# A change to a kernel

A Trainium2 kernel in raw Bass. Each change is traced through the code before it is run; then its result is given, and at the end why.

## The inputs

From the reference program:

~~~python
D_MODEL = 1024
BATCH = 1
SEQ = 512
DEPTH = 2
HEAD_DIM = 64
A_WIDTH = D_MODEL // 2
A_HEADS = A_WIDTH // HEAD_DIM
CHUNK = 128
B_WIDTH = D_MODEL // 2
CONV_WIDTH = 31
IN_WIDTH = 2 * A_WIDTH + 2 * B_WIDTH
ATTN_HEADS = D_MODEL // HEAD_DIM
DILATED_PATTERNS = ((128, 1), (512, 4), (2048, 16))
BLOCK = 128
ROPE_THETA = 10000.0
D_FF = 2816
FFN_CONV_WIDTH = 3
EPS = 1e-6
NEG = -1e30
NSA_Q_HEADS = 6
NSA_KV_HEADS = 2
NSA_HPG = NSA_Q_HEADS // NSA_KV_HEADS
NSA_WIDTH = NSA_Q_HEADS * HEAD_DIM
N_BRANCH = 3
NSA_KV_COLS = N_BRANCH * 2 * NSA_KV_HEADS * HEAD_DIM
CMP_BLOCK = 32
CMP_STRIDE = 16
CMP_HIDDEN = 64
SEL_BLOCK = 64
SEL_TOP_N = 16
WINDOW = 512
FORCE_SCORE = 1.0e4
GLA_HEADS = 6
GLA_DK = 32
GLA_DV = 64
GLA_WIDTH = GLA_HEADS * GLA_DV
GLA_GATE_RANK = 16
GLA_GATE_NORM = 16.0
GLA_CHUNK = 64
POOL_WINDOWS = (2, 4, 8, 16)
POOL_GROUPS = 4
POOL_GROUP = 64
POOL_WIDTH = POOL_GROUPS * POOL_GROUP
MIX_WIDTH = NSA_WIDTH + GLA_WIDTH + POOL_WIDTH
D_FF_2 = 4 * D_MODEL
def setup_inputs(seed=0):
    out = dict(first_inputs(seed))
    for name, value in second_inputs(seed + 1).items():
        if name != "x":
            out[name + "_2"] = value
    return out
def setup_inputs(seed=0):
    import zlib
    import numpy as np
    out = dict(_drawn_inputs(seed))
    spreads = {}
    factors = {'even_norm_g': 2.928,
     'even_b_in': 2.966,
     'even_v_ln_g': 8.0,
     'even_v_ln_b': 8.0,
     'even_b_s': 5.792,
     'even_conv_ln_g': 4.707,
     'even_conv_ln_b': 5.315,
     'odd_norm_g': 8.0,
     'ffn_norm_g': 2.909,
     'ffn_conv_b': 2.888,
     'cmp_pos_2': 22.687,
     'gla_b_gate_2': 8.0,
     'gla_norm_g_2': 23.32,
     'pool_scale_2': 22.406,
     'cmp_w1_2': 2.687}
    for name, (base, spread) in spreads.items():
        noise = np.random.default_rng([zlib.crc32(name.encode()), seed]).standard_normal(out[name].shape)
        drawn = base * np.exp(spread * noise) if base else spread * noise
        out[name] = jnp.asarray(drawn.astype(out[name].dtype))
    for name, factor in factors.items():
        out[name] = (out[name] * factor).astype(out[name].dtype)
    return out
~~~

## The kernel

This version passes the check below. Parts that the changes do not touch are left out, as marked.

~~~python
from contextlib import ExitStack
import numpy as np
import concourse.bass as bass
from concourse import mybir
F32 = mybir.dt.float32
F32R = mybir.dt.float32r
I32 = mybir.dt.int32
ALU = mybir.AluOpType
ACT = mybir.ActivationFunctionType
AX = mybir.AxisListType
P = 128
T = 512
TT = T // P
D = 1024
# ... lines 15 to 17 left out
HC = HALF // P
TAPS = 31
# ... lines 20 to 23 left out
FC = FF // P
# ... lines 25 to 27 left out
HD = 64
PAIRS = D // P
# ... lines 30 to 40 left out
SCORE_SCALE = HD ** -0.5
# ... lines 42 to 46 left out
GLA_DK, GLA_DV = 32, 64
GK = 3 * GLA_DK
# ... lines 49 to 54 left out
F_DOWN = [F_UP[0] + 2 * FC, 0]
O_QKV = F_DOWN[0] + FC
O_OUT = O_QKV + 3 * PAIRS
# ... lines 58 to 72 left out
VEC_COLS = 0
for _n, _w in VECS:
    VEC_AT[_n] = VEC_COLS
    VEC_COLS += _w
VEC_EVEN = VEC_AT["odd_norm_g"]
TABLES = [("identity", P), ("ones", P), ("eps", 2), ("swap2", P), ("cumulate", P), ("head_mean", P),
          ("dilated", T), ("causal", T), ("cos", T), ("sin", T), ("cos2", T), ("sin2", T),
          ("cmp_mask", TT * N_CMP), ("inv_count", 2 * POOL_PAD),
          ("inv_window", 2), ("bias_row", 1), ("gla_mask", P)]
TAB_AT = {}
TAB_COLS = 0
for _n, _w in TABLES:
# ... lines 85 to 90 stand in the diff
ADD = {n: 2 * HC + (FIRST + 1) * i for i, n in enumerate(f"ln{a}_{l}" for l in range(DEPTH2) for a in (1, 2))}
ORDER = (2, 3, 4, 5, 6, 7, 0, 1)
CENT = {n: 2 * HC + DC * i for i, n in enumerate(ADD)}
PART = {n: 1 + 2 * i for i, n in enumerate(ADD)}
NORM, _at = {}, 0
for _i, (_n, _w) in enumerate([("even", DC), ("v", HC), ("conv", HC), ("f0", DC), ("odd", DC), ("f1", DC), ("final", DC)]
# ... lines 97 to 103 left out
H_FILL = {n: DC * i for i, n in enumerate(
    ["even", "even_out", "f0", "odd", "f1"] + [f"{a}{l}" for l in range(DEPTH2) for a in ("in", "out", "up")])}
XR = {n: DC * i for i, n in enumerate(
    ["f0", "odd", "f1", "final"] + [f"{a}{l}" for l in range(DEPTH2) for a in ("ln1_", "half", "ln2_")])}
def z_bank(s):
    return (s + (s >= Z_OG)) % 2
def make_tables():
    t = {}
    i = np.arange(P)
    t["identity"] = np.eye(P)
# ... lines 114 to 116 left out
    half, half2 = HD // 2, 8
    for base in (0, HD):
# ... lines 119 to 129 left out
    cos2, sin2 = np.ones((HD, T)), np.zeros((HD, T))
# ... lines 131 to 136 left out
    t["head_mean"] = ((i[:, None] // HD) == (i[None, :] // HD)) / HD
# ... lines 138 to 143 left out
    last = CMP_STRIDE * np.arange(N_CMP)[None, None, :] + CMP_BLOCK - 1
    t["cmp_mask"] = np.where(last <= token, 0.0, BIG).reshape(P, TT * N_CMP)
    count, window = np.zeros((P, 2, POOL_PAD)), np.zeros((P, 2))
    for g, w in enumerate((2, 4, 8, 16)):
        rows = slice(HD * (g % 2), HD * (g % 2) + HD)
# ... lines 149 to 152 left out
    return np.concatenate([np.asarray(t[n], np.float32).reshape(P, w) for n, w in TABLES], axis=1)
def program(nc, wstream, xt, vecs, tables, spatial_w, spatial_b, gate_w, pool_w, cmp_w1, cmp_w2, cmp_p, out):
    with ExitStack() as ctx:
        def sb(name, shape, dt=F32, scope=ctx):
            return scope.enter_context(nc.sbuf_tensor(name, shape, dt))
# ... lines 158 to 174 stand in the diff
        def tab(name):
            at, w = TAB_AT[name]
            return TAB[:, at:at + w]
        with ExitStack() as even:
# ... lines 179 to 182 left out
            U = sb("U", [P, HC, T], scope=even)
            V = sb("V", [P, HC, T], scope=even)
            VTOK = sb("VTOK", [P, TT, HALF], scope=even)
            WS = sb("WS", [P, 2 * HC, P], scope=even)
            BS = sb("BS", [P, HC, P], scope=even)
            MIX = sb("MIX", [P, 2, T], scope=even)
            Y = sb("Y", [P, DC, T], scope=even)
            ZE = sb("ZE", [P, 2, T], scope=even)
# ... lines 191 to 196 stand in the diff
        ACCS = NBF[:, 0:2, :]
        SG = NBF[:, 2, :]
# ... lines 199 to 208 stand in the diff
            RT = sb("RT", [P, 2, T], scope=odd)
            QS = sb("QS", [P, 2, T], F32R, scope=odd)
            KS = sb("KS", [P, 2, T], F32R, scope=odd)
            KL = sb("KL", [P, T], F32R, scope=odd)
            VT = sb("VT", [P, TT, P], scope=odd)
            PB = sb("PB", [P, 2, 1280], scope=odd)
            PT = sb("PT", [P, 2, 1280], scope=odd)
# ... lines 216 to 223 stand in the diff
            AT = sb("AT", [P, 2, T], scope=mixer)
            GW = sb("GW", [RANK + 1, 2 * GK], scope=mixer)
            PW = sb("PW", [P, 2, P], scope=mixer)
            W2 = sb("W2", [P, 2, P], scope=mixer)
# ... lines 228 to 248 left out
            with ExitStack() as compress:
                W1 = sb("W1", [P, 2, CMP_BLOCK, HD], scope=compress)
# ... lines 251 to 261 left out
        Z_KH = ((Z_KW, Z_VW), (Z_TILES + 3, Z_TILES + 4))
        Z_KL = (Z_KS, Z_KW)
        MIX_CHUNKS = [("nsa", 0), ("nsa", 1), ("pool", 0), ("pool", 1), ("nsa", 2), ("gla", 0), ("gla", 1), ("gla", 2)]
        def mixed(c):
# ... lines 266 to 271 stand in the diff
            MH2 = sb("MH2", [P, F2H, T], F32R, scope=ffn2)
            ML2 = sb("ML2", [P, F2H, T], F32R, scope=ffn2)
        w_loaded = [sem("w_loaded0"), sem("w_loaded1")]
        w_hi = sem("w_hi")
        w_lo = sem("w_lo")
        tile_done = sem("tile_done")
# ... lines 278 to 310 left out
        f_conv = sem("f_conv")
        f_silu = sem("f_silu")
        f_mid = sem("f_mid")
        f_mhi = sem("f_mhi")
# ... lines 315 to 320 stand in the diff
        o_turn = sem("o_turn")
        o_vt = sem("o_vt")
        o_hi = sem("o_hi")
        o_lo = sem("o_lo")
# ... lines 325 to 393 left out
        COL_AT = {0: 0, 1: 512, 3: 896, 2: 1024}
# ... lines 395 to 398 left out
        def _(sp):
# ... lines 400 to 403 left out
            sp.dma_start(VEC[:, 0:VEC_EVEN], vecs[:, 0:VEC_EVEN]).then_inc(c_loaded, 16)
            load_x(0)
            sp.dma_start(TAB[:, 0:TAB_EVEN], tables[:, 0:TAB_EVEN]).then_inc(c_loaded, 16)
# ... lines 407 to 411 left out
            sp.dma_start(VEC[:, VEC_EVEN:], vecs[:, VEC_EVEN:]).then_inc(r_loaded, 16)
            sp.dma_start(TAB[:, TAB_EVEN:], tables[:, TAB_EVEN:]).then_inc(r_loaded, 16)
# ... lines 414 to 422 left out
        def _(pool):
# ... lines 424 to 428 left out
            for l in range(DEPTH2):
                pool.wait_ge(tile_done, L_IN[l])
                for dst, src in ((GW, gate_w), (PW, pool_w), (W2, cmp_w2), (CP, cmp_p), (W1, cmp_w1)):
                    pool.dma_start(dst[:], src[l]).then_inc(m_loaded, 16)
# ... lines 433 to 459 left out
        def _(act):
            def split_hi(i, c, first=False):
                b = c % 2
                act.wait_ge(w_loaded[b], 16 * (i + c // 2 + 1))
                if not first:
                    act.wait_ge(tile_done, 2 * i + c - 1)
                act.activation(WH[:, b, :], RAW[:, b, :], ACT.Copy).then_inc(w_hi, 1)
# ... lines 467 to 473 left out
            def root(nm, bank, width):
# ... lines 475 to 477 left out
                act.activation(STD[:], PS[:, bank, :], ACT.Sqrt, scale=1.0 / width, bias=eps).then_inc(n_std, 1)
            def rows_hi(buf, base):
                for n in range(DC):
                    act.wait_ge(n_row, base + n + 1)
                    act.activation(HH[:, n, :], buf[:, n, :], ACT.Copy).then_inc(h_hi, 1)
            def fill_scaled(buf, gain, waits):
                for n in range(DC):
                    act.wait_ge(*waits[n])
                    act.activation(HH[:, n, :], X[:, n, :], ACT.Identity, scale=vec(gain, n)).then_inc(h_hi, 1)
# ... lines 487 to 502 left out
            def gelu(s):
                j = s - 2 * HC
                act.wait_ge(e_z, s + 1)
                dst = V[:, j, :] if j < HC else U[:, j - HC, :]
                act.activation(dst, ZE[:, s % 2, :], ACT.Gelu_apprx_tanh,
                               bias=vec("even_b_in", 4 + j if j < HC else j - HC)).then_inc(e_gelu, 1)
            def y_high(n):
                act.wait_ge(e_y, n + 1)
                act.activation(HH[:, n, :], Y[:, n, :], ACT.Copy).then_inc(h_hi, 1)
            for j in range(HC):
# ... lines 513 to 515 left out
                for k in range(*DIAG_PARTS[j:j + 2]):
                    ins = act.activation(TAPD[:, k, :], tab("identity"), ACT.Identity,
                                         scale=vec("even_conv_w", (HC - 1) * TAPS + k))
# ... lines 519 to 532 left out
            for t in range(TT):
                act.wait_ge(e_vt, t + 1)
                act.activation(VTOK[:, t, :], PS[:, 2 + t, :], ACT.Copy).then_inc(e_vtok, 1)
# ... lines 536 to 546 left out
            for n in range(HC):
# ... lines 548 to 553 left out
                act.activation(HH[:, HC + n, :], Y[:, HC + n, :], ACT.Copy).then_inc(h_hi, 1)
            for k in range(4, DC + 1):
                split_hi(0, E_OUT + k)
            act.wait_ge(r_loaded, 32)
            def conv_ffn(l):
# ... lines 559 to 562 left out
                split_hi(base, 1)
                root(f"f{l}", 2, D)
                def last_tap(i, b, first=False):
                    if b == 0 and not first:
                        act.wait_ge(f_silu, FC * l + i)
                    w = VEC[:, bass.ds(VEC_AT[cv] + 8 * i + 4 * b, 4)]
                    act.wait_ge(f_z, 2 * FC * l + 2 * i + b + 1)
                    act.activation(ACCS[:, b, :], ZF[:, b, :], ACT.Identity, scale=w[:, 2:3], bias=w[:, 3:4]).then_inc(f_acc, 1)
# ... lines 571 to 573 left out
                def high(i):
                    act.wait_ge(f_mid, FC * l + i + 1)
                    act.activation(MH[:, bass.ds(i, 1), :], MID[:], ACT.Copy).then_inc(f_mhi, 1)
                split_hi(base, 2)
                last_tap(0, 0, first=True)
                split_hi(base, 3)
                last_tap(0, 1)
                gate(0)
                with act.Fori(1, FC) as i:
                    split_hi(base + i, 2)
                    last_tap(i, 0)
                    high(i - 1)
                    split_hi(base + i, 3)
# ... lines 587 to 590 left out
                with act.Fori(1, FC // 2) as i:
                    for b in range(2):
                        split_hi(down + i, b)
                split_hi(down + FC // 2, 0)
            conv_ffn(0)
            def exps(u, PB=PB, NEGMAX=NEGMAX, SUM=SUM):
                for q, i in enumerate(ROW_ORDER):
                    for e in range(2):
# ... lines 599 to 601 left out
                        act.activation(row, row, ACT.Exp, scale=-1.0, bias=NEGMAX[:, 4 * e + i:4 * e + i + 1],
                                       accum_out=SUM[:, 4 * e + i:4 * e + i + 1]).then_inc(at_exp, 1)
            def keep_pt(u, PT=PT):
                for e in range(2):
                    act.wait_ge(at_pt, 2 * u + e + 1)
# ... lines 607 to 631 stand in the diff
                for e in range(2):
                    own, other = slice(e * HD, (e + 1) * HD), slice((1 - e) * HD, (2 - e) * HD)
                    act.activation(KS[own, e, :], KR[own, :], ACT.Copy)
                    ins = act.activation(KS[other, e, :], KR[own, :], ACT.Copy)
                ins.then_inc(o_high, 1)
            def heads_out(j):
                act.wait_ge(at_o, j + 1)
# ... lines 639 to 672 stand in the diff
            conv_ffn(1)
            bring_root("final")
            squares(NBF, X, range(DC), x_ready, XR["final"])
            split_hi(0, L_IN[0] + 1)
            root("final", 2, D)
# ... lines 678 to 688 left out
            def mix_layer(l):
                z0 = L_IN[l]
                def high_queries(jj):
# ... lines 692 to 694 left out
                    for e in range(2):
                        own = slice(e * HD, (e + 1) * HD)
                        ins = act.activation(ZS[own, Z_QS[jj][e], :], ZT[own, Z_Q[jj], :], ACT.Copy)
                    ins.then_inc(k_high, 1)
                def high_keys(b):
# ... lines 700 to 702 left out
                    for e in range(2):
                        own = slice(e * HD, (e + 1) * HD)
                        ins = act.activation(ZS[own, Z_KH[b][e], :], ZT[own, Z_KL[b], :], ACT.Copy)
                    ins.then_inc(k_own, 1)
                    act.wait_ge(k_own, 2 * l + b + 1)
                    for e in range(2):
                        own, other = slice(e * HD, (e + 1) * HD), slice((1 - e) * HD, (2 - e) * HD)
                        ins = act.activation(ZS[other, Z_KH[b][e], :], ZS[own, Z_KH[b][e], :].bitcast(F32), ACT.Copy)
                    ins.then_inc(k_high, 1)
                def hi(s):
                    split_hi(0, z0 + s)
                def take(s):
                    act.wait_ge(tile_done, z0 + s + 1)
                    ps = PS[:, z_bank(s), :]
                    if s == Z_GATE:
                        ins = act.activation(ZT[:, s, :], ps, ACT.Identity, bias=tab("bias_row"))
                    elif s in Z_PU:
                        act.wait_ge(m_zero, l + 1)
                        ins = act.activation(PU[:, Z_PU.index(s), POOL_PAD:], ps, ACT.Copy)
# ... lines 722 to 746 left out
                def inverse():
                    act.wait_ge(g_q, l + 1)
                    act.activation(GA[:], BC[:], ACT.Exp, scale=-1.0).then_inc(g_inv, 1)
# ... lines 750 to 756 left out
                def keep_compressed():
                    act.wait_ge(c_kv, l + 1)
                    act.activation(KCS[:], PS[:, 5, 0:N_CMP], ACT.Copy)
                    act.activation(VCS[:], PS[0:N_CMP, 6, 0:P], ACT.Copy).then_inc(c_kept, 1)
                def cmp_exp(jj):
                    act.wait_ge(c_sm, 2 * (NSA_PAIRS * l + jj) + 2)
                    act.activation(PC[:], PC[:], ACT.Exp, scale=-1.0).then_inc(c_x, 1)
                def cmp_keep(jj):
                    act.wait_ge(c_t, NSA_PAIRS * l + jj + 1)
                    act.activation(PTC, PS[0:N_CMP, 5:7, :], ACT.Copy).then_inc(c_ptc, 1)
# ... lines 767 to 770 left out
                def keep_gla_keys():
# ... lines 772 to 774 left out
                    act.activation(view[:, 1, :], PS[:, 7, 0:4 * GK], ACT.Copy).then_inc(g_ktok, 1)
# ... lines 776 to 791 left out
                def mix_high(c):
# ... lines 793 to 800 left out
                    act.activation(HH[:, c, :], mixed(c), ACT.Copy).then_inc(h_hi, 1)
# ... lines 802 to 891 left out
            def square_ffn(l):
                for half in range(2):
                    up = L_IN[l] + Z_TILES + DC + half * 2 * F2H
                    done = F2C * l + F2H * half
                    with act.Fori(0, F2H // 2) as i:
                        for b in range(2):
                            act.wait_ge(tile_done, up + 2 * i + b + 1)
# ... lines 899 to 901 left out
                            act.activation(MH2[:, bass.ds(2 * i + b, 1), :], SB[:, b, :], ACT.Copy).then_inc(q_hi, 1)
# ... lines 903 to 912 left out
        def _(pe):
            def project(i, c, bank=None):
                b = c % 2
                bank = b if bank is None else bank
                pe.wait_ge(w_lo, 2 * i + c + 1)
                for k in range(DC):
                    w = slice(k * P, (k + 1) * P)
                    pe.matmul(PS[:, bank, :], WH[:, b, w], HH[:, k, :], start=(k == 0), stop=False)
                    pe.matmul(PS[:, bank, :], WH[:, b, w], HL[:, k, :], start=False, stop=False)
                    last = pe.matmul(PS[:, bank, :], WL[:, b, w], HH[:, k, :], start=False, stop=(k == DC - 1))
                    if k == DC - 1:
                        last.then_inc(tile_done, 1)
            def add_rows(i, c, rh, rl, first, final, frees=None, order=ORDER):
# ... lines 926 to 936 left out
                last.then_inc(tile_done, 1)
            def sum_rows(buf, bank, waits, done, part=None):
# ... lines 939 to 942 left out
                if part:
                    pe.wait_ge(*part)
                    pe.matmul(PS[:, bank, :], tab("ones"), MU[:], start=False, stop=True).then_inc(done, 1)
# ... lines 946 to 950 left out
            def first_tiles(i, fill, tiles, buf=None, nm=None):
                pe.wait_ge(w_lo, 2 * i + tiles)
                behind = DC // 2 if tiles == 2 else 2 if buf else 0
                for step in range(DC + behind):
                    for b in range(tiles):
# ... lines 956 to 963 left out
                        if k == DC - 1:
                            last.then_inc(tile_done, 1)
# ... lines 966 to 1016 left out
            def conv_ffn(l):
                base = F_UP[l] // 2
                first_tiles(base, H_FILL[f"f{l}"], 1, NBF, f"f{l}")
                project(base, 1)
                with pe.Fori(1, FC) as i:
                    for b in range(2):
                        pe.wait_ge(f_z, 2 * FC * l + 2 * i + b - 1)
                        project(base + i, b)
# ... lines 1025 to 1054 left out
            def turn_p(u, PB=PB):
                for e in range(2):
                    pe.wait_ge(at_p, 2 * u + e + 1)
                    for i in range(TT):
                        for k in range(i + 1):
                            at = COL_AT[k] + (i - k) * P
                            last = pe.transpose(head_banks(e)[:, at:at + P],
                                                PB[:, e, ROW_AT[i] + k * P:ROW_AT[i] + (k + 1) * P], tab("identity"))
                    last.then_inc(at_pt, 1)
            def values(u, vt, PT=PT):
                pe.wait_ge(at_ptc, 2 * u + 2)
                for k in range(TT):
                    for e in range(2):
                        last = pe.matmul(PS[e * HD:(e + 1) * HD, 2, k * P:T], vt[:, k, e * HD:(e + 1) * HD],
# ... lines 1069 to 1078 stand in the diff
                    own = slice(e * HD, (e + 1) * HD)
                    pe.matmul(out, QS[own, e, qs], KL[own, ks], start=start, stop=False)
                def full(out, e, qs, ks, stop):
                    return pe.matmul(out, QS[:, e, qs], KS[:, e, ks], start=False, stop=stop)
                pe.wait_ge(o_low, 2 * j + 2)
# ... lines 1084 to 1112 stand in the diff
                if k == 0:
                    pe.wait_ge(o_lo, DC)
                add_rows(0, O_OUT + k, OH[:, k, :], OL[:, k, :], k == 0, k == DC - 1)
            conv_ffn(1)
            pe.wait_ge(x_ready, XR["final"] + 3)
# ... lines 1118 to 1125 left out
            def mix_layer(l):
                z0 = L_IN[l]
                def tile(s):
# ... lines 1129 to 1134 left out
                    project(0, z0 + s, z_bank(s))
                def kept(s):
                    pe.wait_ge(z_kept, Z_TILES * l + s + 1)
                def gate_logits():
                    kept(Z_GATE)
                    for t in range(TT):
                        last = pe.transpose(PS[:, 6, t * P:(t + 1) * P], ZT[:, Z_GATE, t * P:(t + 1) * P], tab("identity"))
# ... lines 1142 to 1147 left out
                def cumulate():
                    pe.wait_ge(g_ls, l + 1)
                    for a in range(2):
                        for t in range(TT):
                            last = pe.matmul(PS[0:GK, 4 + a, t * P:(t + 1) * P], LS[:, t, a * GK:(a + 1) * GK], tab("cumulate"),
                                             start=True, stop=True)
                    last.then_inc(g_cum, 1)
                def swap(q):
# ... lines 1156 to 1158 left out
                    pe.matmul(PS[:, SWAPS[q][1], :], tab("swap2"), ZT[:, SWAPS[q][0], :], start=True, stop=True)\
# ... lines 1160 to 1201 left out
                def unit_scores(k, frees):
                    b, jj = divmod(k, NSA_PAIRS)
                    def short(out, e, qs, ks, start):
                        own = slice(e * HD, (e + 1) * HD)
# ... lines 1206 to 1214 left out
                def turn_gla_keys():
# ... lines 1216 to 1218 left out
                    for t in range(TT):
                        for a in range(2):
                            at = (t % 2) * 2 * GK + a * GK
# ... lines 1222 to 1233 left out
                def chunk_states():
                    pe.wait_ge(g_ktok, l + 1)
                    pe.wait_ge(g_vtok, l + 1)
                    for a in range(2):
                        for c in range(GLA_CHUNKS - 1):
                            rows = slice((c % 2) * GLA_CHUNK, (c % 2 + 1) * GLA_CHUNK)
                            for h in range(3):
                                k = a * GK + h * GLA_DK
                                v = (3 * a + h) * GLA_DV
                                at = (4 * a + c // 2) * GLA_DV
# ... lines 1244 to 1278 left out
                def gla_squares(n):
# ... lines 1280 to 1282 left out
                    pe.matmul(PS[:, 4, :], tab("head_mean"), ZT[:, SQ[n], :], start=True, stop=True).then_inc(g_ms, 1)
# ... lines 1284 to 1398 left out
        def _(dve):
            def split_lo(i, c):
                b = c % 2
                dve.wait_ge(w_hi, 2 * i + c + 1)
                dve.tensor_tensor(WL[:, b, :], RAW[:, b, :], WH[:, b, :].bitcast(F32), ALU.subtract).then_inc(w_lo, 1)
# ... lines 1404 to 1414 left out
            def centre(buf, order):
                for n in order:
                    dve.tensor_tensor(buf[:, n, :], buf[:, n, :], MU[:], ALU.subtract).then_inc(n_cent, 1)
# ... lines 1418 to 1428 left out
            def low(buf, n, fill):
                dve.wait_ge(h_hi, fill + n + 1)
                dve.tensor_tensor(HL[:, n, :], buf[:, n, :], HH[:, n, :].bitcast(F32), ALU.subtract).then_inc(h_lo, 1)
            def low_scaled(n, gain, fill):
                dve.wait_ge(h_hi, fill + n + 1)
                dve.scalar_tensor_tensor(HL[:, n, :], X[:, n, :], vec(gain, n), HH[:, n, :].bitcast(F32), ALU.mult,
                                         ALU.subtract).then_inc(h_lo, 1)
            def add_out(out_no, last_slot, scale=None, gain=None, fill=None):
                for n in range(DC):
                    if n < DC - 1:
                        dve.wait_ge(y_done, (DC - 1) * out_no + n + 1)
                    else:
                        dve.wait_ge(tile_done, last_slot + 1)
# ... lines 1442 to 1456 left out
            def normed(s):
                dve.wait_ge(tile_done, s + 1)
# ... lines 1459 to 1462 left out
                dve.tensor_tensor(ZE[:, s % 2, :], PS[:, s % 2, :], RSTD[:], ALU.mult).then_inc(e_z, 1)
# ... lines 1464 to 1488 left out
            def mix_y(n):
# ... lines 1490 to 1495 left out
                dve.tensor_tensor(Y[:, n, :], MIX[:, n % 2, :], U[:, n, :], ALU.mult).then_inc(e_y, 1)
# ... lines 1497 to 1511 left out
            for n in range(HC):
                dve.tensor_tensor(NB[:, n, :], V[:, n, :], RSTDV[:], ALU.mult).then_inc(n_row, 1)
# ... lines 1514 to 1531 left out
            for n in range(HC):
                dve.tensor_tensor(NB[:, n, :], CONV[:, n, :], RSTDV[:], ALU.mult).then_inc(n_row, 1)
# ... lines 1534 to 1541 left out
            def conv_ffn(l, out_no, gain, fill):
# ... lines 1543 to 1546 left out
                def normed(i, b, first=False):
                    if not first:
                        dve.wait_ge(f_conv, 2 * FC * l + 2 * i + b - 1)
                    dve.wait_ge(tile_done, 2 * (base + i) + b + 1)
                    dve.tensor_tensor(ZF[:, b, :], PS[:, b, :], RSTD[:], ALU.mult).then_inc(f_z, 1)
# ... lines 1552 to 1560 left out
                def gated(i, first=False):
# ... lines 1562 to 1565 left out
                    dve.tensor_tensor(MID[:], SG[:], ACCS[:, 1, :], ALU.mult).then_inc(f_mid, 1)
                def gated_low(i):
                    dve.wait_ge(f_mhi, FC * l + i + 1)
                    dve.tensor_tensor(ML[:, bass.ds(i, 1), :], MID[:], MH[:, bass.ds(i, 1), :].bitcast(F32), ALU.subtract)\
                       .then_inc(f_mlo, 1)
                for b in range(2):
                    normed(0, b, first=True)
                    split_lo(base, b + 2)
                    taps(0, b)
                def pair(i, first=False):
                    normed(i, 0)
                    split_lo(base + i, 2)
# ... lines 1578 to 1580 left out
                    split_lo(base + i, 3)
# ... lines 1582 to 1589 left out
                with dve.Fori(1, FC // 2) as i:
                    for b in range(2):
                        split_lo(down + i, b)
                split_lo(down + FC // 2, 0)
                add_out(out_no, F_DOWN[l] + FC - 1, gain=gain, fill=fill)
            conv_ffn(0, 1, "odd_norm_g", H_FILL["odd"])
            def maxima(u, mask, PB=PB, NEGMAX=NEGMAX, SUM=SUM):
                for q, i in enumerate(ROW_ORDER):
                    for e in range(2):
# ... lines 1599 to 1603 left out
                        dve.tensor_tensor_reduce(PB[:, e, row], head_banks(e)[:, row], tab(mask)[:, T - w:T], 1.0, 3.0e38,
                                                 ALU.add, ALU.min, NEGMAX[:, 4 * e + i:4 * e + i + 1]).then_inc(at_max, 1)
            def divide(u, gates=None, PB=PB, SUM=SUM, RCP=RCP):
                for e in range(2):
# ... lines 1608 to 1610 left out
                    if gates is not None:
                        dve.tensor_tensor(RCP[:, 4 * e:4 * e + 4], RCP[:, 4 * e:4 * e + 4], gates(e), ALU.mult)
                        dve.drain()
                    for i in range(TT):
                        row = PB[:, e, ROW_AT[i]:ROW_AT[i] + (i + 1) * P]
# ... lines 1616 to 1636 stand in the diff
                for e in range(2):
                    own = slice(e * HD, (e + 1) * HD)
                    ins = dve.tensor_tensor(KL[own, :], KR[own, :], KS[own, e, :].bitcast(F32), ALU.subtract)
                ins.then_inc(o_low, 1)
            def normed_v(m, c, b):
                dve.wait_ge(tile_done, O_QKV + 6 * m + c + 1)
                dve.tensor_tensor(VRAW[:], PS[:, b, :], RSTD[:], ALU.mult).then_inc(o_v, 1)
            def heads_low(j):
                dve.wait_ge(o_hi, j + 1)
                dve.tensor_tensor(OL[:, bass.ds(j, 1), :], PS[:, 2, :], OH[:, bass.ds(j, 1), :].bitcast(F32), ALU.subtract)\
                   .then_inc(o_lo, 1)
            split_lo(base, 1)
            split_lo(base, 2)
            spread("odd")
# ... lines 1651 to 1682 stand in the diff
            add_out(2, O_OUT + DC - 1, gain="ffn_norm_g1", fill=H_FILL["f1"])
            conv_ffn(1, 3, None, None)
            squares_part(NBF, FIRST, "final")
            split_lo(0, L_IN[0] + 1)
            spread("final")
            rows(X, X, "final_norm_g", H_FILL["in0"])
            def layer_norm(nm, fill, slot=None):
# ... lines 1690 to 1695 left out
                if slot:
                    split_lo(0, slot)
# ... lines 1698 to 1702 left out
                for n in range(DC + 1):
                    if n < DC:
                        dve.scalar_tensor_tensor(NB2[:, n, :], X[:, n, :], vec(gain, n), RSTD[:], ALU.mult, ALU.mult)\
                           .then_inc(n_row, 1)
                    if n and fill is not None:
                        dve.wait_ge(h_hi, fill + n)
                        dve.scalar_tensor_tensor(HL[:, n - 1, :], NB2[:, n - 1, :], vec(bias, n - 1), HH[:, n - 1, :].bitcast(F32),
                                                 ALU.add, ALU.subtract).then_inc(h_lo, 1)
            def mix_layer(l):
                z0 = L_IN[l]
                def lo(s):
                    split_lo(0, z0 + s)
                def kept(s):
                    dve.wait_ge(z_kept, Z_TILES * l + s + 1)
                def gate_logs():
                    dve.wait_ge(g_soft, l + 1)
                    ls = LS[:].rearrange("p (a b) c -> p a (b c)", a=2)
                    dve.scalar_tensor_tensor(ls, PS[:, 2:4, 0:4 * GK], 0.0, ls, ALU.min, ALU.subtract).then_inc(g_ls, 1)
                def chunked(x):
                    return x.rearrange("p a (c t) -> p a c t", t=GLA_CHUNK)
                def from_end():
                    dve.wait_ge(g_grow, l + 1)
                    for a in range(2):
                        bc = chunked(BC[:])[:, a]
                        ends = bc[:, :, GLA_CHUNK - 1:GLA_CHUNK].to_broadcast([GK, GLA_CHUNKS, GLA_CHUNK])
                        ins = dve.tensor_tensor(chunked(GB[:])[:, a], ends, bc, ALU.subtract)
                    ins.then_inc(g_diff, 1)
                def decay_queries():
                    kept(Z_GQ + 1)
                    q = ZT[0:GK, Z_GQ:Z_GQ + 2, :]
                    dve.scalar_tensor_tensor(q, q, GLA_DK ** -0.5, GA[:], ALU.mult, ALU.mult).then_inc(g_q, 1)
                def decay_keys():
                    kept(Z_GK + 1)
                    dve.wait_ge(g_end, l + 1)
                    dve.tensor_tensor(GB[:], ZT[0:GK, Z_GK:Z_GK + 2, :], GB[:], ALU.mult).then_inc(g_ke, 1)
                def inverse_keys():
                    dve.wait_ge(g_inv, l + 1)
                    k = ZT[0:GK, Z_GK:Z_GK + 2, :]
                    dve.tensor_tensor(k, k, GA[:], ALU.mult).then_inc(g_ki, 1)
# ... lines 1742 to 1749 left out
                def low_queries(jj):
                    dve.wait_ge(k_high, 5 * l + 2 + jj)
                    for e in range(2):
                        own, other = slice(e * HD, (e + 1) * HD), slice((1 - e) * HD, (2 - e) * HD)
# ... lines 1754 to 1756 left out
                def low_keys(b):
                    dve.wait_ge(k_own, 2 * l + b + 1)
                    for e in range(2):
                        own = slice(e * HD, (e + 1) * HD)
# ... lines 1761 to 1774 left out
                def cmp_soft(jj):
# ... lines 1776 to 1789 left out
                    dve.tensor_tensor(PC[:], PC[:], least, ALU.subtract).then_inc(c_sm, 1)
                def gate(b, jj, e):
                    return GT[:, :, 3 * (NSA_PAIRS * e + jj) + b]
                def cmp_divide(jj):
# ... lines 1794 to 1806 left out
                    dve.tensor_tensor(PC[:], PC[:], share, ALU.mult).then_inc(c_p, 1)
# ... lines 1808 to 1861 left out
                def gla_gate(n):
                    dve.wait_ge(g_sil, l + 1)
                    o = ZT[:, Z_GV + n, :]
                    dve.tensor_tensor(o, o, ZT[:, Z_OG + n, :], ALU.mult).then_inc(g_y, 1)
                def mix_low(c):
                    dve.wait_ge(h_hi, H_FILL[f"out{l}"] + c + 1)
                    dve.tensor_tensor(HL[:, c, :], mixed(c), HH[:, c, :].bitcast(F32), ALU.subtract).then_inc(h_lo, 1)
# ... lines 1869 to 1949 left out
            def square_ffn(l):
                for half in range(2):
                    up = L_IN[l] + Z_TILES + DC + half * 2 * F2H
                    done = F2C * l + F2H * half
                    with dve.Fori(0, F2H // 2) as i:
                        for b in range(2):
                            dve.wait_ge(q_relu, done + 2 * i + b + 1)
                            dve.tensor_tensor(SB[:, b, :], RB[:, b, :], RB[:, b, :], ALU.mult).then_inc(q_sq, 1)
                            split_lo(up // 2 + i, b + 2)
                            dve.wait_ge(q_hi, done + 2 * i + b + 1)
                            dve.tensor_tensor(ML2[:, bass.ds(2 * i + b, 1), :], SB[:, b, :],
                                              MH2[:, bass.ds(2 * i + b, 1), :].bitcast(F32), ALU.subtract).then_inc(q_lo, 1)
# ... lines 1962 to 1983 left out
def lay_out(a):
# ... lines 1985 to 1988 left out
    def ffn(l):
        up = a["ffn_w_up"][l]
        both = np.stack([up[:, :FF].reshape(D, FC, P), up[:, FF:].reshape(D, FC, P)], 2).reshape(D, 2 * FF)
# ... lines 1992 to 1996 left out
    for l in range(DEPTH2):
        w = a["w_in_2"][l]
        at = np.cumsum([0, 384, 768, 18, 192, 192, 384, 16, 384, 256])
# ... lines 2000 to 2058 left out
~~~

## The check

Each version is built for the chip and then run in the instruction-level simulator with its race detector on. The run must end, and the outputs must be finite and agree with the reference within bounds. A version can fail by a data race, a semaphore race, a deadlock, NaN or inf, wrong values, a read of memory that it has not written, or a refusal by the build. The simulator fills memory that was never written with NaN and refuses most reads of bytes that still belong to an earlier tile. The race detector takes semaphore waits and drains, with what follows from them, as order. Queue order serves between TensorE's matmuls and transposes, except in the row-tile case below; on another engine it does not order a compute instruction's write after an earlier compute instruction's read, whatever the distance. It also counts as data races, when nothing orders them, two engines on one PSUM bank and 32-partition quadrant, reads included; two matmuls from different row tiles of one tiling mode into one bank and quadrant; and two Pool instructions in which different Q7 cores both read or both write the same 16 partitions, the cores being counted from each operand's start partition. A wait on an engine's compute instruction covers its earlier compute instructions. Most reads of SBUF or PSUM bytes last written under another tensor's name are refused, padding included.

## Change 1, to the kernel above

~~~diff
--- before.py
+++ after.py
@@ -85,6 +85,10 @@
     TAB_AT[_n] = (TAB_COLS, _w)
     TAB_COLS += _w
 TAB_EVEN = TAB_AT["swap2"][0]
+ROW_BYTES = 2048
+SMALL = 128
+TAB_FILL = (-SMALL - (TAB_COLS + 7) // 8 * 32) % ROW_BYTES // 4
+SCOPE_FILL = (-((VEC_COLS + 7) // 8 * 32) - 64) % ROW_BYTES // 4
 UNIT0 = [PAIRS, PAIRS + 2 * NSA_PAIRS]
 UNITS = 2 * NSA_PAIRS
 FIRST = 5
@@ -158,17 +162,18 @@
         def sem(name):
             return ctx.enter_context(nc.semaphore(name))
         PS = ctx.enter_context(nc.psum_tensor("PS", [P, 8, T], F32))
+        TAB = sb("TAB", [P, TAB_COLS])
+        sb("FILL", [P, TAB_FILL])
         X = sb("X", [P, DC, T])
         HH = sb("HH", [P, DC, T], F32R)
         HL = sb("HL", [P, DC, T], F32R)
         RAW = sb("RAW", [P, 2, D])
         WH = sb("WH", [P, 2, D], F32R)
         WL = sb("WL", [P, 2, D], F32R)
-        VEC = sb("VEC", [P, VEC_COLS])
-        TAB = sb("TAB", [P, TAB_COLS])
         MU = sb("MU", [P, T])
         RSTD = sb("RSTD", [P, T])
         STD = sb("STD", [P, T])
+        VEC = sb("VEC", [P, VEC_COLS])
         WARM = sb("WARM", [P, len(NORM)])
         def vec(name, j=0):
             return VEC[:, VEC_AT[name] + j:VEC_AT[name] + j + 1]
@@ -191,6 +196,7 @@
             RSTDV = sb("RSTDV", [P, T], scope=even)
         TAPD = Y[:].rearrange("p a b -> p (a b)")[:, 0:TAPS * P].rearrange("p (k m) -> p k m", m=P)
         with ExitStack() as ffn:
+            sb("FILLF", [P, SCOPE_FILL], scope=ffn)
             NBF = sb("NBF", [P, DC, T], scope=ffn)
             MH = sb("MH", [P, FC, T], F32R, scope=ffn)
             ML = sb("ML", [P, FC, T], F32R, scope=ffn)
@@ -199,10 +205,11 @@
         MID = NBF[:, 3, :]
         ZF = NBF[:, 4:6, :]
         with ExitStack() as odd:
+            sb("FILLO", [P, SCOPE_FILL], scope=odd)
             NBO = sb("NBO", [P, DC, T], scope=odd)
             COSR, SINR = NBO[:, 0, :], NBO[:, 1, :]
-            QRAW = sb("QRAW", [P, T], scope=odd)
-            KRAW = sb("KRAW", [P, T], scope=odd)
+            OH = sb("OH", [P, PAIRS, T], F32R, scope=odd)
+            OL = sb("OL", [P, PAIRS, T], F32R, scope=odd)
             VRAW = sb("VRAW", [P, T], scope=odd)
             QR = sb("QR", [P, T], scope=odd)
             KR = sb("KR", [P, T], scope=odd)
@@ -216,8 +223,6 @@
             NEGMAX = sb("NEGMAX", [P, 8], scope=odd)
             SUM = sb("SUM", [P, 8], scope=odd)
             RCP = sb("RCP", [P, 8], scope=odd)
-            OH = sb("OH", [P, PAIRS, T], F32R, scope=odd)
-            OL = sb("OL", [P, PAIRS, T], F32R, scope=odd)
         with ExitStack() as mixer:
             ZT = sb("ZT", [P, Z_TILES, T], scope=mixer)
             GVTOK = sb("GVTOK", [P, TT, 6 * GLA_DV], scope=mixer)
@@ -266,6 +271,7 @@
             kind, n = MIX_CHUNKS[c]
             return PU[:, n, POOL_PAD:] if kind == "pool" else ZT[:, NSA_OUT[n] if kind == "nsa" else Z_GV + n, :]
         with ExitStack() as ffn2:
+            sb("FILL2", [P, SCOPE_FILL], scope=ffn2)
             NB2 = sb("NB2", [P, DC, T], scope=ffn2)
             RB = sb("RB", [P, 2, T], scope=ffn2)
             SB = sb("SB", [P, 2, T], scope=ffn2)
@@ -315,6 +321,7 @@
         f_mlo = sem("f_mlo")
         o_raw = sem("o_raw")
         o_v = sem("o_v")
+        o_cos = sem("o_cos")
         o_rope = sem("o_rope")
         o_high = sem("o_high")
         o_low = sem("o_low")
@@ -607,25 +614,20 @@
                     act.activation(PT[:, e, :], head_banks(e)[:, 0:1280], ACT.Copy).then_inc(at_ptc, 1)
             bring_root("odd")
             fill_scaled(NBO, "odd_norm_g", new_x("odd"))
-            def raw(dst, side, scale, m, c, b):
+            def moves(side, m, c):
                 act.wait_ge(tile_done, O_QKV + 6 * m + c + 1)
-                act.activation(dst, PS[:, b, :], ACT.Copy, scale=scale)
                 for head in range(0, P, HD):
                     for to, at in ((head, head + HD // 2), (head + HD // 2, head)):
-                        ins = act.activation(RT[to:to + HD // 2, side, :], PS[at:at + HD // 2, b, :], ACT.Copy, scale=scale)
+                        ins = act.activation(RT[to:to + HD // 2, side, :], PS[at:at + HD // 2, c % 2, :], ACT.Copy)
                 ins.then_inc(o_raw, 1)
-            def raw_k(m, c, b):
-                raw(KRAW[:], 0, 1.0, m, c, b)
-            def raw_q(m, c, b):
-                raw(QRAW[:], 1, -SCORE_SCALE, m, c, b)
-            def keep_vt(j, b):
+            def keep_vt(j):
                 act.wait_ge(o_turn, j + 1)
-                act.activation(VT[:], PS[:, b, :].rearrange("p (a b) -> p a b", a=TT), ACT.Copy).then_inc(o_vt, 1)
+                act.activation(VT[:].rearrange("p (a b) c -> p a (b c)", a=2), PS[:, 4:8:3, T // 2:], ACT.Copy).then_inc(o_vt, 1)
             def high_q(j):
                 act.wait_ge(o_rope, 2 * j + 2)
                 for e in range(2):
                     own = slice(e * HD, (e + 1) * HD)
-                    ins = act.activation(QS[own, e, :], QR[own, :], ACT.Copy)
+                    ins = act.activation(QS[own, e, :], QR[own, :], ACT.Copy, scale=-SCORE_SCALE)
                 ins.then_inc(o_high, 1)
             def high_k(j):
                 act.wait_ge(o_rope, 2 * j + 1)
@@ -639,34 +641,37 @@
                 act.activation(OH[:, bass.ds(j, 1), :], PS[:, 2, :], ACT.Copy).then_inc(o_hi, 1)
             base = O_QKV // 2
             split_hi(base, 1)
-            raw_k(0, 0, 0)
+            moves(0, 0, 0)
             root("odd", 2, D)
             split_hi(base, 2)
-            raw_q(0, 1, 1)
+            moves(1, 0, 1)
             split_hi(base, 3)
             high_k(0)
             high_q(0)
-            def pair_step(m, r):
+            split_hi(base, 4)
+            def pair_step(m, r, last=False):
                 j = 2 * m + r
-                c = 3 * (r + 1)
+                c = 3 * r + 4
+                moves(0, m, c - 1)
                 exps(j)
-                keep_vt(j, (c + 1) % 2)
+                keep_vt(j)
                 split_hi(base + 3 * m, c + 1)
-                raw_k(m, c, c % 2)
                 keep_pt(j)
                 split_hi(base + 3 * m, c + 2)
+                moves(1, m, c)
+                if not last:
+                    split_hi(base + 3 * m, c + 3)
                 high_k(j + 1)
-                raw_q(m, c + 1, (c + 1) % 2)
+                high_q(j + 1)
                 heads_out(j)
-                split_hi(base + 3 * m, c + 3)
-                high_q(j + 1)
             with act.Fori(0, PAIRS // 2 - 1) as m:
                 for r in range(2):
                     pair_step(m, r)
-            pair_step(PAIRS // 2 - 1, 0)
+            pair_step(PAIRS // 2 - 1, 0, True)
             exps(PAIRS - 1)
-            keep_vt(PAIRS - 1, 1)
             keep_pt(PAIRS - 1)
+            act.wait_ge(o_turn, PAIRS)
+            act.activation(VT[:], PS[:, 0, :].rearrange("p (a b) -> p a b", a=TT), ACT.Copy).then_inc(o_vt, 1)
             heads_out(PAIRS - 1)
             for k in range(DC):
                 split_hi(0, O_OUT + k + 1)
@@ -1069,10 +1074,11 @@
                                          PT[:, e, COL_AT[k]:COL_AT[k] + (TT - k) * P], start=(k == 0), stop=(k == TT - 1))
                 last.then_inc(at_o, 1)
             base = O_QKV // 2
-            def turn_v(j, b):
+            def turn_v(j):
                 pe.wait_ge(o_v, j + 1)
                 for t in range(TT):
-                    last = pe.transpose(PS[:, b, t * P:(t + 1) * P], VRAW[:, t * P:(t + 1) * P], tab("identity"))
+                    last = pe.transpose(PS[:, 4 + 3 * (t // 2), T // 2 + (t % 2) * P:T // 2 + (t % 2 + 1) * P],
+                                        VRAW[:, t * P:(t + 1) * P], tab("identity"))
                 last.then_inc(o_turn, 1)
             def pair_scores(j):
                 def short(out, e, qs, ks, start):
@@ -1084,29 +1090,41 @@
                 scores(short, full, {})
             first_tiles(base, H_FILL["odd"], 1, NBO, "odd")
             project(base, 1)
-            pe.wait_ge(o_raw, 1)
+            pe.wait_ge(o_cos, 1)
             project(base, 2)
+            pe.wait_ge(o_cos, 2)
+            project(base, 3)
+            turn_v(0)
             pair_scores(0)
-            turn_v(0, 0)
-            def pair_step(m, r):
+            def pair_step(m, r, last=False):
                 j = 2 * m + r
-                c = 3 * (r + 1)
-                pe.wait_ge(o_raw, 2 * j + 2)
+                c = 3 * r + 4
+                pe.wait_ge(o_v, j + 1)
                 project(base + 3 * m, c)
+                pe.wait_ge(o_vt, j + 1)
                 turn_p(j)
-                pe.wait_ge(o_vt, j + 1)
-                project(base + 3 * m, c + 1)
+                if not last:
+                    pe.wait_ge(o_cos, 2 * j + 3)
+                    project(base + 3 * m, c + 1)
                 values(j, VT)
-                pe.wait_ge(o_raw, 2 * j + 3)
-                project(base + 3 * m, c + 2)
+                if not last:
+                    pe.wait_ge(o_cos, 2 * j + 4)
+                    project(base + 3 * m, c + 2)
+                    turn_v(j + 1)
                 pe.wait_ge(o_lo, j + 1)
                 pair_scores(j + 1)
-                turn_v(j + 1, c % 2)
             with pe.Fori(0, PAIRS // 2 - 1) as m:
                 for r in range(2):
                     pair_step(m, r)
-            pair_step(PAIRS // 2 - 1, 0)
+            pair_step(PAIRS // 2 - 1, 0, True)
+            pe.wait_ge(o_cos, 2 * PAIRS)
+            project(base, 3 * PAIRS - 1)
             turn_p(PAIRS - 1)
+            pe.wait_ge(o_v, PAIRS)
+            for t in range(TT):
+                last = pe.transpose(PS[:, 0, t * P:(t + 1) * P], VRAW[:, t * P:(t + 1) * P], tab("identity"))
+            last.then_inc(o_turn, 1)
+            pe.wait_ge(o_vt, PAIRS)
             values(PAIRS - 1, VT)
             for k in range(DC):
                 pe.wait_ge(o_lo, k + 1)
@@ -1616,21 +1634,18 @@
                         ins = dve.tensor_scalar(row, row, RCP[:, 4 * e + i:4 * e + i + 1], None, ALU.mult)
                     ins.then_inc(at_p, 1)
             base = O_QKV // 2
-            def rope(raw, dst, side, j):
+            def rope(dst, side, j, c):
                 dve.wait_ge(o_raw, 2 * j + side + 1)
-                dve.tensor_tensor(dst, raw, COSR, ALU.mult)
+                dve.tensor_tensor(dst, PS[:, c % 2, :], COSR, ALU.mult).then_inc(o_cos, 1)
                 dve.tensor_tensor(RT[:, side, :], RT[:, side, :], SINR, ALU.mult)
                 dve.drain()
                 dve.tensor_tensor(dst, dst, RT[:, side, :], ALU.add).then_inc(o_rope, 1)
-            def rope_q(j):
-                rope(QRAW[:], QR[:], 1, j)
-            def rope_k(j):
-                rope(KRAW[:], KR[:], 0, j)
             def low_q(j):
                 dve.wait_ge(o_high, 2 * j + 2)
                 for e in range(2):
                     own, other = slice(e * HD, (e + 1) * HD), slice((1 - e) * HD, (2 - e) * HD)
-                    ins = dve.tensor_tensor(QS[other, e, :], QR[own, :], QS[own, e, :].bitcast(F32), ALU.subtract)
+                    ins = dve.scalar_tensor_tensor(QS[other, e, :], QR[own, :], -SCORE_SCALE, QS[own, e, :].bitcast(F32),
+                                                   ALU.mult, ALU.subtract)
                 ins.then_inc(o_low, 1)
             def low_k(j):
                 dve.wait_ge(o_high, 2 * j + 1)
@@ -1651,32 +1666,35 @@
             dve.tensor_tensor(COSR, tab("cos"), RSTD[:], ALU.mult)
             dve.tensor_tensor(SINR, tab("sin"), RSTD[:], ALU.mult)
             dve.drain()
-            rope_k(0)
-            rope_q(0)
+            rope(KR[:], 0, 0, 0)
+            rope(QR[:], 1, 0, 1)
             split_lo(base, 3)
             low_k(0)
             low_q(0)
             normed_v(0, 2, 0)
-            def pair_step(m, r):
+            split_lo(base, 4)
+            def pair_step(m, r, last=False):
                 j = 2 * m + r
-                c = 3 * (r + 1)
+                c = 3 * r + 4
                 maxima(j, "dilated")
+                rope(KR[:], 0, j + 1, c - 1)
                 divide(j)
                 split_lo(base + 3 * m, c + 1)
-                rope_k(j + 1)
                 split_lo(base + 3 * m, c + 2)
+                rope(QR[:], 1, j + 1, c)
+                if not last:
+                    split_lo(base + 3 * m, c + 3)
+                    normed_v(m, c + 1, (c + 1) % 2)
                 low_k(j + 1)
-                rope_q(j + 1)
+                low_q(j + 1)
                 heads_low(j)
-                split_lo(base + 3 * m, c + 3)
-                low_q(j + 1)
-                normed_v(m, c + 2, c % 2)
             with dve.Fori(0, PAIRS // 2 - 1) as m:
                 for r in range(2):
                     pair_step(m, r)
-            pair_step(PAIRS // 2 - 1, 0)
+            pair_step(PAIRS // 2 - 1, 0, True)
             maxima(PAIRS - 1, "dilated")
             divide(PAIRS - 1)
+            normed_v(0, 3 * PAIRS - 1, 1)
             heads_low(PAIRS - 1)
             for k in range(DC):
                 split_lo(0, O_OUT + k + 1)
~~~

### Trace

1. Hunks in order.
   - Constants TAB_FILL and SCOPE_FILL.
   - TAB moves to the front, FILL follows it, and VEC moves after STD.
   - FILLF, FILLO and FILL2 head the ffn, odd and ffn2 scopes. QRAW and KRAW go; OH and OL move up behind NBO.
   - New semaphore `o_cos`.
   - ACT: `moves` writes only RT, `keep_vt` reads banks 4 and 7, `high_q` scales, and the steps are reordered.
   - PE: `turn_v` writes the upper halves of banks 4 and 7. Projections run one tile further ahead, and the tail is new.
   - DVE: `rope` reads PSUM, `low_q` becomes `scalar_tensor_tensor`, and the steps are reordered.

2. Fill sizes. The listed tables up to `sin2` take 642 + 3072 = 3714 columns. With N_CMP 31 and an assumed POOL_PAD of 16, TAB_COLS is 4001, padded to 16032 bytes, so TAB_FILL is 56 columns (224 B). SCOPE_FILL is under 2 KiB; VEC_COLS stands partly in omitted lines. In the ffn scope, NBF, MH and ML take 16+44+44 = 104 KiB, X/HH/HL 48, RAW/WH/WL 24, TAB about 16, and MU/RSTD/STD 6. That makes 198 KiB plus VEC and fills of a few KiB, under about 208. The mixer total cannot be formed, but it grows only by FILL. Odd shrinks by 4 KiB before its fill.

3. Does the shift make scopes collide in time? NBO and NBF carry the same fill, so they still coincide. OH now lies where MH lies. MH is rewritten in `conv_ffn(1)` only after its projections, which need X and so every out-projection tile. NBF, shifted, overlaps the even tensors. Its squares need final x rows, which need all of HH/HL and so all reads of Y. In the mixer, ZT comes first, so the tensors loaded by DMA lie far past NBF's 18 KiB. No unordered overlap appears.

4. Slot numbering. K, Q and V of unit j are tiles 3j, 3j+1 and 3j+2. The PE prologue runs tiles 0, 1, 2, 3. A step with `c = 3 * r + 4` runs c (Q of j+1), c+1 (V of j+1) and c+2 (K of j+2).
   - m=0, r=0: 4, 5, 6.
   - m=0, r=1: 7, 8, 9.
   - m=2, r=1: 19, 20, 21.
   - Last (m=3, r=0): 22 only, then `project(base, 3 * PAIRS - 1)` is 23.
   
   Splits on ACT and DVE: the prologue ends at 4, each step does c+1..c+3 (5,6,7; 8,9,10; ... 20,21,22), and the last does 23 and 24. The output loop goes on from 25. Nothing is skipped or doubled.

5. Projection banks. Tile 2 overwrites bank 0 after `o_cos` 1. That product follows `dve.wait_ge(o_raw, ...)`, so ACT's moves out of bank 0 are covered too. Tile 3 overwrites bank 1 after `o_cos` 2. In step j, tile c replaces V of j and waits `o_v` j+1. Tile c+1 replaces K of j+1 and waits `o_cos` 2j+3, the K product (k0=1, q0=2, k1=3). Tile c+2 replaces Q of j+1 and waits 2j+4. Each count names the right reader. ACT and DVE never read one of these banks together, because DVE waits `o_raw`.

6. Banks 4 and 7. `head_banks` is in omitted lines. Its 1280 columns, with projections in 0 and 1 and `values` in 2, fit banks 2-4 and 5-7, which leaves the last 256 columns of 4 and 7 free. `turn_v` t=0..3 goes to bank 4 columns 256 and 384, then bank 7 the same. `PS[:, 4:8:3, T // 2:]` reads [P,2,256] into VT as t = 2a+b, which agrees.

7. Does the scores' start flag destroy V? The Trainium skill's PSUM page says `first_mm` clears the bank's bits, not the data, and those bytes stay readable by ScalarE. The transposes do not accumulate and finish before the score groups open. V survives.

8. Collision on 4 and 7. DVE `maxima(j)` reads them and so does ACT `keep_vt(j)`. ACT first runs `exps(j)`, whose rows are what maxima produce; the wait itself is in omitted lines 599-601, but it must cover each row. So maxima are over. PE waits `o_vt` j+1 before `turn_p(j)`. `turn_v(j+1)` follows `values(j)`, which waits `at_ptc` 2j+2, so `keep_pt` is over. For j=0, `o_v` 1 follows all earlier DVE work. Closed.

9. WAR on SBUF.
   - VRAW: `normed_v` waits for a tile PE issued after `turn_v(j)`.
   - VT: `keep_vt(j+1)` waits `o_turn` j+2, after `values(j)`.
   - RT sides: ACT passed `o_rope` 2j+1 and 2j+2 in `high_k(j)` and `high_q(j)`.
   - KR and QR: `low_k(j)` and `low_q(j)` read them on DVE, where queue order is not enough. `pair_scores(j)` waits `o_low` 2j+2 and `maxima(j)` depends on those scores, so both reads precede the next ropes.
   - KS and QS: `high_k(j+1)` waits `o_rope` 2j+3, issued after `maxima(j)`, hence after PE's reads.

10. Deadlock in a step? DVE `rope` K needs ACT `moves(0)`, placed before `exps`; its tile was projected before the scores. `divide` frees `turn_p`, then `keep_pt`. `split_hi` c+2 needs tile c, which waits only `o_v` j+1 and an earlier split. Moves of Q lead to rope Q and `o_cos` 2j+4. Meanwhile tile c+1 needs `o_cos` 2j+3 and `split_lo` c+1, both already past. `normed_v` needs tile c+1, and `turn_v(j+1)` needs `normed_v`. `heads_out` needs `values(j)`, which PE issues before its wait on 2j+4. No cycle.

11. Tail. `o_v` is 1+6 = 7 after the last step, enough for step j=6. Tile 23 goes to bank 1 after `o_cos` 16, so K7 (bank 1) and Q7 (bank 0) are both read. DVE reaches `normed_v(0, 23, 1)` after `divide(7)`. PE turns into bank 0, `o_turn` becomes 8, ACT copies after `keep_pt(7)`, `o_vt` becomes 8, and `values(7)` follows. The out projection then finds banks 0 and 1 released by `o_vt` and `o_v`.

12. Values and operands. The scale -1/8 is a power of two, so moving it to `high_q` and `low_q` is exact. The signs agree: high = r(-q/8), low = -q/8 - high. `rope` has one PSUM input. `low_q` has both tensor inputs on the same start partition. The drain stands before the final add.

13. No fault found. The riskiest access is `keep_vt` on banks 4 and 7, closed by `exps` before it and `pe.wait_ge(o_vt, j + 1)` after it. Residual doubt lies in the unseen `head_banks`, mixer space and fill widths. The forecast is a pass.

Verdict before the run: it passes the check (chance of passing: 83 in 100).

### Result

The version passed the check. It also gave the right result on a Trainium2 chip.

## Why change 1 passed

A near version failed with a data race:

~~~text
PsumBankConflict: PSUM bank conflict (core 0): DVE READ(PS) and the earlier Activation READ(PS) both use PSUM bank 1, partitions 0-31, and nothing orders them: the earlier instruction is Activation instruction #317 and engine DVE is only synchronized with Activation instructions through #315.
Prior Instruction I-620 : ACT Activation out=[dt.float32@RT_set+33280:[[1024, 32], [1, 512]]] in=[dt.float32@PS_set+512:[[4096, 32], [1, 512]], 0, 1, 0] func=ActivationFunctionType.Copy 
[cut]
~~~

From that version to this one (the hunks that bear on the fault; 5 others are left out):

~~~diff
--- before.py
+++ after.py
@@ -1638,9 +1635,7 @@
                     ins.then_inc(at_p, 1)
             base = O_QKV // 2
-            def cosine(dst, m, c):
-                dve.wait_ge(tile_done, O_QKV + 6 * m + c + 1)
+            def rope(dst, side, j, c):
+                dve.wait_ge(o_raw, 2 * j + side + 1)
                 dve.tensor_tensor(dst, PS[:, c % 2, :], COSR, ALU.mult).then_inc(o_cos, 1)
-            def sine(dst, side, j):
-                dve.wait_ge(o_raw, 2 * j + side + 1)
                 dve.tensor_tensor(RT[:, side, :], RT[:, side, :], SINR, ALU.mult)
                 dve.drain()
@@ -1672,9 +1667,7 @@
             dve.tensor_tensor(SINR, tab("sin"), RSTD[:], ALU.mult)
             dve.drain()
-            cosine(KR[:], 0, 0)
-            sine(KR[:], 0, 0)
-            cosine(QR[:], 0, 1)
+            rope(KR[:], 0, 0, 0)
+            rope(QR[:], 1, 0, 1)
             split_lo(base, 3)
-            sine(QR[:], 1, 0)
             low_k(0)
             low_q(0)
@@ -1684,12 +1677,10 @@
                 j = 2 * m + r
                 c = 3 * r + 4
-                cosine(KR[:], m, c - 1)
                 maxima(j, "dilated")
+                rope(KR[:], 0, j + 1, c - 1)
                 divide(j)
                 split_lo(base + 3 * m, c + 1)
-                cosine(QR[:], m, c)
-                sine(KR[:], 0, j + 1)
                 split_lo(base + 3 * m, c + 2)
-                sine(QR[:], 1, j + 1)
+                rope(QR[:], 1, j + 1, c)
                 if not last:
                     split_lo(base + 3 * m, c + 3)
~~~

The fragile point is the projection bank read by two engines: ACT's `moves` copies rows out of `PS[:, c % 2, :]` and DVE multiplies the same bank by `COSR`. The check's rule counts two engines on one PSUM bank and quadrant as a race, reads included; the PSUM page of the Trainium skill says such reads also collide on the chip.

In this version `dve.wait_ge(o_raw, 2 * j + side + 1)` stands before `dve.tensor_tensor(dst, PS[:, c % 2, :], COSR, ALU.mult)`. `o_raw` rises with the last of the four moves, and a wait covers ACT's earlier ones.

The near version's `cosine` waited only on `tile_done`, which says the projection is finished but not that ACT has left the bank. Its message names a DVE read and an ACT Copy in bank 1, partitions 0-31. The Copy goes from `PS_set+512` to `RT_set+33280`, which is 32 * 1024 + 512: partition 32, side 1, so a Q move. The DVE partner is likely `cosine(QR[:], 0, 1)`. DVE was synchronized through Activation #315, likely the `split_hi(base, 2)` copy just before `moves(1, 0, 1)`; #317 fits the second move.

Because the product now follows the moves, `o_cos` alone can free the bank for PE.

The trace in hindsight. The forecast was right. Step 5 decided it: "ACT and DVE never read one of these banks together, because DVE waits `o_raw`" is the order the near version lacked. 

Step 2 guessed `POOL_PAD` and left the mixer total open. Steps 6 and 8 rested on the left-out `head_banks` and on the left-out wait in `exps`, and the end of step 11 on the left-out body of `add_rows`. The pass settles that the build finds space and that the simulator's detector accepts those bank uses. The separate chip run gave the right result.

To carry over. When a vector operand moves from an SBUF copy to the PSUM bank that another engine also reads, check that its wait covers that engine's last read; a wait on the matmul alone does not order the two readers.
